# Start-up schedule reordered: first four weight units loaded, split and multiplied as two pairs, across the sync, scalar, vector and tensor queues

A Trainium2 kernel in raw Bass, reviewed for correctness before it was run.

## The reference

~~~python
import math
import jax, jax.numpy as jnp
from jax import lax
import numpy as np
D_MODEL = 1024
BATCH = 1
SEQ = 512
DEPTH = 1
CHUNK = 64
SSD_DIM = D_MODEL
SSD_HEAD_DIM = 64
SSD_HEADS = SSD_DIM // SSD_HEAD_DIM
SSD_NGROUPS = 2
SSD_STATE = 128
SSD_CONV = 4
POOL_DIM = D_MODEL
POOL_WINDOWS = (2, 4, 8, 16)
POOL_GROUPS = len(POOL_WINDOWS)
POOL_GROUP_DIM = POOL_DIM // POOL_GROUPS
MIX_DIM = SSD_DIM + POOL_DIM
CONV_DIM = SSD_DIM + 2 * SSD_NGROUPS * SSD_STATE
IN_DIM = SSD_DIM + CONV_DIM + SSD_HEADS + POOL_DIM
D_FF = 2816
NORM_EPS = 1e-6
kernel_name = "hybrid_ssd_pool_macaron_block"
def rms_norm(x, g):
    xf = x.astype(jnp.float32)
    y = xf * lax.rsqrt(jnp.mean(xf * xf, axis=-1, keepdims=True) + NORM_EPS)
    return (y * g.astype(jnp.float32)).astype(x.dtype)
def swiglu(h, w_gate, w_up, w_down):
    return (jax.nn.silu(h @ w_gate) * (h @ w_up)) @ w_down
def causal_depthwise_conv(u, w, b):
    c = u.shape[-1]
    y = lax.conv_general_dilated(
        u, w.astype(u.dtype)[:, None, :], window_strides=(1,),
        padding=[(SSD_CONV - 1, 0)], dimension_numbers=('NWC', 'WIO', 'NWC'),
        feature_group_count=c)
    return y + b.astype(u.dtype)
def ssd_chunked_scan(xh, dt, A, Bh, Ch):
    b, s, h, p = xh.shape
    n = Bh.shape[-1]
    c = s // CHUNK
    X = (xh * dt[..., None]).reshape(b, c, CHUNK, h, p)
    Bc = Bh.reshape(b, c, CHUNK, h, n)
    Cc = Ch.reshape(b, c, CHUNK, h, n)
    A_cs = jnp.cumsum((dt * A).reshape(b, c, CHUNK, h).transpose(0, 3, 1, 2), axis=-1)
    causal = jnp.tril(jnp.ones((CHUNK, CHUNK), dtype=bool))
    L = jnp.exp(jnp.where(causal, A_cs[..., :, None] - A_cs[..., None, :], -jnp.inf))
    y_diag = jnp.einsum('bclhn,bcshn,bhcls,bcshp->bclhp', Cc, Bc, L, X)
    decay_states = jnp.exp(A_cs[..., -1:] - A_cs)
    states = jnp.einsum('bclhn,bhcl,bclhp->bchpn', Bc, decay_states, X)
    chunk_decay = jnp.exp(A_cs[..., -1])
    def step(carry, inp):
        st, dec = inp
        return dec[..., None, None] * carry + st, carry
    _, prev = lax.scan(step, jnp.zeros((b, h, p, n), jnp.float32),
                       (states.transpose(1, 0, 2, 3, 4), chunk_decay.transpose(2, 0, 1)))
    prev = prev.transpose(1, 0, 2, 3, 4)
    y_off = jnp.einsum('bclhn,bchpn,bhcl->bclhp', Cc, prev, jnp.exp(A_cs))
    return (y_diag + y_off).reshape(b, s, h, p)
def ssd_group(z, xbc, dt_raw, conv_w, conv_b, dt_bias, a_log, d_skip, ssd_norm):
    b, s, _ = z.shape
    xbc = jax.nn.silu(causal_depthwise_conv(xbc, conv_w, conv_b)).astype(jnp.float32)
    gn = SSD_NGROUPS * SSD_STATE
    xs = xbc[..., :SSD_DIM].reshape(b, s, SSD_HEADS, SSD_HEAD_DIM)
    rep = SSD_HEADS // SSD_NGROUPS
    Bh = jnp.repeat(xbc[..., SSD_DIM:SSD_DIM + gn].reshape(b, s, SSD_NGROUPS, SSD_STATE), rep, axis=2)
    Ch = jnp.repeat(xbc[..., SSD_DIM + gn:].reshape(b, s, SSD_NGROUPS, SSD_STATE), rep, axis=2)
    dt = jax.nn.softplus(dt_raw.astype(jnp.float32) + dt_bias.astype(jnp.float32))
    A = -jnp.exp(a_log.astype(jnp.float32))
    y = ssd_chunked_scan(xs, dt, A, Bh, Ch) + d_skip.astype(jnp.float32)[:, None] * xs
    yg = (y.reshape(b, s, SSD_DIM) * jax.nn.silu(z.astype(jnp.float32))).reshape(b, s, SSD_NGROUPS, -1)
    yg = yg * lax.rsqrt(jnp.mean(yg * yg, axis=-1, keepdims=True) + NORM_EPS)
    return (yg.reshape(b, s, SSD_DIM) * ssd_norm.astype(jnp.float32)).astype(z.dtype)
def multiscale_pool_group(u, pool_w, pool_scale):
    b, s, _ = u.shape
    uf = u.astype(jnp.float32).reshape(b, s, POOL_GROUPS, POOL_GROUP_DIM)
    csp = jnp.pad(jnp.cumsum(uf, axis=1), ((0, 0), (1, 0), (0, 0), (0, 0)))
    t = jnp.arange(s)
    outs = []
    for gi, win in enumerate(POOL_WINDOWS):
        cg = csp[:, :, gi]
        lo = jnp.pad(cg[:, :s + 1 - win], ((0, 0), (win - 1, 0), (0, 0)))
        cnt = jnp.minimum(t + 1, win).astype(jnp.float32)[None, :, None]
        outs.append((cg[:, 1:] - lo) / cnt - uf[:, :, gi])
    pooled = jnp.stack(outs, axis=2)
    y = jnp.einsum('bsgc,gcd->bsgd', pooled, pool_w.astype(jnp.float32)).reshape(b, s, POOL_DIM)
    return (y * pool_scale.astype(jnp.float32)).astype(u.dtype)
def setup_inputs(seed: int = 0) -> dict:
    key = jax.random.key(seed)
    ks = jax.random.split(key, 24)
    f32 = jnp.float32
    def nrm(k, shape, scale):
        return jax.random.normal(k, shape, f32) * scale
    def gain(k, shape):
        return 1.0 + 0.05 * jax.random.normal(k, shape, f32)
    L = DEPTH
    dt0 = jnp.exp(jax.random.uniform(ks[9], (L, SSD_HEADS), f32) * (math.log(0.1) - math.log(1e-3)) + math.log(1e-3))
    dt_bias = dt0 + jnp.log(-jnp.expm1(-dt0))
    return {
        "x": jax.random.normal(ks[0], (BATCH, SEQ, D_MODEL), f32),
        "ffn1_norm": gain(ks[1], (L, D_MODEL)),
        "ffn1_w_gate": nrm(ks[2], (L, D_MODEL, D_FF), D_MODEL ** -0.5),
        "ffn1_w_up": nrm(ks[3], (L, D_MODEL, D_FF), D_MODEL ** -0.5),
        "ffn1_w_down": nrm(ks[4], (L, D_FF, D_MODEL), D_FF ** -0.5),
        "mix_norm": gain(ks[5], (L, D_MODEL)),
        "w_in": nrm(ks[6], (L, D_MODEL, IN_DIM), D_MODEL ** -0.5),
        "conv_w": nrm(ks[7], (L, SSD_CONV, CONV_DIM), SSD_CONV ** -0.5),
        "conv_b": nrm(ks[8], (L, CONV_DIM), 0.02),
        "dt_bias": dt_bias,
        "a_log": jnp.log(jax.random.uniform(ks[10], (L, SSD_HEADS), f32, 1.0, 16.0)),
        "d_skip": gain(ks[11], (L, SSD_HEADS)),
        "ssd_norm": gain(ks[12], (L, SSD_DIM)),
        "pool_w": nrm(ks[13], (L, POOL_GROUPS, POOL_GROUP_DIM, POOL_GROUP_DIM), POOL_GROUP_DIM ** -0.5),
        "pool_scale": gain(ks[14], (L, POOL_DIM)),
        "w_out": nrm(ks[15], (L, MIX_DIM, D_MODEL), MIX_DIM ** -0.5),
        "ffn2_norm": gain(ks[16], (L, D_MODEL)),
        "ffn2_w_gate": nrm(ks[17], (L, D_MODEL, D_FF), D_MODEL ** -0.5),
        "ffn2_w_up": nrm(ks[18], (L, D_MODEL, D_FF), D_MODEL ** -0.5),
        "ffn2_w_down": nrm(ks[19], (L, D_FF, D_MODEL), D_FF ** -0.5),
        "final_norm": gain(ks[20], (D_MODEL,)),
    }
def reference(x, ffn1_norm, ffn1_w_gate, ffn1_w_up, ffn1_w_down, mix_norm, w_in, conv_w, conv_b,
              dt_bias, a_log, d_skip, ssd_norm, pool_w, pool_scale, w_out, ffn2_norm,
              ffn2_w_gate, ffn2_w_up, ffn2_w_down, final_norm):
    for i in range(DEPTH):
        x = x + 0.5 * swiglu(rms_norm(x, ffn1_norm[i]), ffn1_w_gate[i], ffn1_w_up[i], ffn1_w_down[i])
        h = rms_norm(x, mix_norm[i])
        proj = h @ w_in[i]
        o1 = SSD_DIM
        o2 = o1 + CONV_DIM
        o3 = o2 + SSD_HEADS
        z, xbc, dt_raw, u = proj[..., :o1], proj[..., o1:o2], proj[..., o2:o3], proj[..., o3:]
        y_ssd = ssd_group(z, xbc, dt_raw, conv_w[i], conv_b[i], dt_bias[i], a_log[i], d_skip[i], ssd_norm[i])
        y_pool = multiscale_pool_group(u, pool_w[i], pool_scale[i])
        x = x + jnp.concatenate([y_ssd, y_pool], axis=-1) @ w_out[i]
        x = x + 0.5 * swiglu(rms_norm(x, ffn2_norm[i]), ffn2_w_gate[i], ffn2_w_up[i], ffn2_w_down[i])
    return rms_norm(x, final_norm)
_drawn_inputs = setup_inputs
def setup_inputs(seed=0):
    import zlib
    import numpy as np
    out = dict(_drawn_inputs(seed))
    spreads = {}
    factors = {'conv_b': 4.047, 'ffn2_norm': 3.817}
    for name, (base, spread) in spreads.items():
        noise = np.random.default_rng([zlib.crc32(name.encode()), seed]).standard_normal(out[name].shape)
        drawn = base * np.exp(spread * noise) if base else spread * noise
        out[name] = __import__('jax').numpy.asarray(drawn.astype(out[name].dtype))
    for name, factor in factors.items():
        out[name] = (out[name] * factor).astype(out[name].dtype)
    return out
~~~

## The kernel before

This version passed the check below.

Parts that the change does not touch are left out, as marked.

~~~python
from contextlib import ExitStack
import numpy as np
import concourse.bass as bass
from concourse import mybir
F32 = mybir.dt.float32
F32R = mybir.dt.float32r
ALU = mybir.AluOpType
ACT = mybir.ActivationFunctionType
P = 128
S = 512
D = 1024
DK = D // P
DFF = 2816
FT = DFF // P
EPS = 1e-6
HEADS = 16
HD = D // HEADS
GROUPS = 2
HG = HEADS // GROUPS
LOW = 32
SPLIT = LOW + HEADS
STATE = 128
CH = 128
NC = S // CH
HALF = S // 2
TAPS = 4
CONV = D + 2 * GROUPS * STATE
CT = CONV // P
WINDOWS = (2, 4, 8, 16)
PG = D // len(WINDOWS)
PAD = 16
RING = 4
UB = 8
DOWN = (6, 6, 5, 5)
DOWN0 = (0, 6, 12, 17)
LAST_BANK, LAST_TOKENS, LAST_STAT = (5, 1), (7, 3), (0, 2)
N_GU = 2 * FT
N_DOWN = 4 * DK
M_FFN1 = 0
M_MIX = N_GU + N_DOWN
U_DT = 0
U_CONV = 1
U_Z = U_CONV + CT
U_U = U_Z + DK
U_POOL = U_U + DK
U_OUTP = U_POOL + 2
U_OUTS = U_OUTP + DK
M_FFN2 = M_MIX + U_OUTS + DK
N_UNITS = M_FFN2 + N_GU + N_DOWN
CONV_ORDER = (8, 9, 10, 11, 0, 1, 2, 3, 4, 5, 6, 7)
R_N1, R_MIX, R_N2, R_CW, R_CB = 0, 8, 16, 24, 24 + TAPS * CT
R_SSDN = R_CB + CT
R_PS = R_SSDN + DK
R_ALL = R_PS + DK
POOL_BANKS = (1, 0, 2, 3, 4, 5, 6, 7)
SCRATCH = ("dt", "b0", "b1", "acs", "col", "x0", "x1", "x2", "x3", "state00", "state01", "state02",
           "x4", "x5", "x6", "x7", "state10", "state11", "state12", "stat0", "stat1")
SC = {name: i for i, name in enumerate(SCRATCH)}
U_ORDER = (6, 7, 4, 5, 2, 3, 0, 1)
SPLIT_AT = (12, 14, 15)
def cols(tile):
    return slice(tile * S, (tile + 1) * S) if isinstance(tile, int) else bass.ds(tile * S, S)
def block(tile):
    return slice(tile * P, (tile + 1) * P) if isinstance(tile, int) else bass.ds(tile * P, P)
def one(i):
    return slice(i, i + 1) if isinstance(i, int) else bass.ds(i, 1)
def build(nc, t, out):
    with ExitStack() as ctx:
        def sb(name, shape, dt=F32):
            return ctx.enter_context(nc.sbuf_tensor(name, shape, dt))
        def sem(name):
            return ctx.enter_context(nc.semaphore(name))
        raw = sb("w_raw", [P, RING, UB, P])
        whi = sb("w_hi_part", [P, RING, UB, P], F32R)
        wlo = sb("w_lo_part", [P, RING, UB, P], F32R)
        xT = sb("xT", [P, DK * S])
        xghi = sb("xghi", [P, DK * S], F32R)
# ... lines 78 to 95 left out
        KB = 1024
# ... lines 97 to 145 left out
        PB = [ctx.enter_context(nc.psum_tensor(f"bank{i}", [P, S], F32)) for i in range(8)]
        landed = [sem(f"landed{i}") for i in range(RING)]
        w_hi, w_lo = sem("w_hi"), sem("w_lo")
        unit_done = sem("unit_done")
# ... lines 150 to 182 left out
        tstat, tstd, trstd = sem("tstat"), sem("tstd"), sem("trstd")
        half_landed = [sem(f"half_landed{i}") for i in range(RING)]
        first_hi, first_lo = sem("first_hi"), sem("first_lo")
        in_sq, in_inv, in_diags = sem("in_sq"), sem("in_inv"), sem("in_diags")
        out_even, out_odd = sem("out_even"), sem("out_odd")
        dve_own = sem("dve_own")
        wg = [w[0].rearrange("(k p) f -> p k f", p=P) for w in (t["ffn1_w_gate"], t["ffn2_w_gate"])]
        wu = [w[0].rearrange("(k p) f -> p k f", p=P) for w in (t["ffn1_w_up"], t["ffn2_w_up"])]
        wd = [w[0].rearrange("(k p) f -> p k f", p=P) for w in (t["ffn1_w_down"], t["ffn2_w_down"])]
        w_in = t["w_in"][0].rearrange("(k p) f -> p k f", p=P)
# ... lines 193 to 201 left out
        def half(h):
            return slice(h * HALF, (h + 1) * HALF)
        def doublings(i):
            return U_ORDER[i] // 2 + 1
        def pool_output(engine, q):
            if q % 4 == 3:
                engine.wait_ge(unit_done, M_MIX + U_POOL + q // 4 + 1)
            else:
                engine.wait_ge(pool_mm, q + 1 - (q + 1) // 4)
        blk = ctx.enter_context(nc.Block())
        @blk.sync
        def _(sp):
            def fetch(m, i, src, blocks=UB, width=P):
                sp.wait_ge(w_hi, i * RING + (m - RING + 1))
                sp.wait_ge(w_lo, i * RING + (m - RING + 1))
                dst = raw[:, slot(m), 0:blocks, :]
                if width != P:
                    dst = raw[:, slot(m), :, :].rearrange("p (g c) n -> p g (c n)", c=width // P)
                sp.dma_start(dst, src).then_inc(landed[slot(m)], 16)
            def ffn_fetch(f, m0):
                def gate_up(i):
                    for j in range(4):
                        w = (wg, wu)[j % 2][f]
                        c = i * (2 * P) + (j // 2) * P
                        c = slice(c, c + P) if isinstance(c, int) else bass.ds(c, P)
                        fetch(m0 + j, i, w[:, :, c])
                if f:
                    gate_up(0)
                with sp.Fori(1, FT // 2) as i:
                    gate_up(i)
                with sp.Fori(0, DK) as i:
                    for j in range(4):
                        fetch(m0 + N_GU + j, i, wd[f][:, DOWN0[j]:DOWN0[j] + DOWN[j], block(i)], DOWN[j])
            rows = ((t["ffn1_norm"], R_N1), (t["mix_norm"], R_MIX), (t["ffn2_norm"], R_N2),
                    (t["ssd_norm"], R_SSDN), (t["pool_scale"], R_PS), (t["conv_b"], R_CB))
            def row(a, r, landing):
                v = a[0].rearrange("(k p) -> k p", p=P)
                sp.dma_start(prow[r:r + v.shape[0], :], v).then_inc(landing, 16)
            row(*rows[0], norm_landed)
            for lo in (0, UB // 2):
                ks = slice(lo, lo + UB // 2)
                for m in range(RING):
                    w = (wg, wu)[m % 2][0]
                    landing = half_landed[m] if lo == 0 else landed[m]
                    sp.dma_start(raw[:, m, ks, :], w[:, ks, block(m // 2)]).then_inc(landing, 16)
            for a, r in rows[1:]:
                row(a, r, par_landed)
            sp.dma_start(prow[R_CW:R_CW + TAPS * CT, :],
                         t["conv_w"][0].rearrange("w (k p) -> (w k) p", p=P)).then_inc(par_landed, 16)
            ffn_fetch(0, M_FFN1)
            sp.dma_start(dt_bias[:, :], t["dt_bias"][0].rearrange("(h a) -> h a", a=1)).then_inc(alog_landed, 16)
            sp.dma_start(a_exp[:, :], t["a_log"][0].partition_broadcast(P)).then_inc(alog_landed, 16)
            sp.dma_start(skip_row[:, :], t["d_skip"][0].partition_broadcast(P)).then_inc(alog_landed, 16)
            m = M_MIX
            fetch(m + U_DT, 0, w_in[:, :, T0:T0 + P])
            for i, tile in enumerate(CONV_ORDER):
                fetch(m + U_CONV + i, 0, w_in[:, :, C0 + tile * P:C0 + (tile + 1) * P])
            for i in range(DK):
                fetch(m + U_Z + i, 0, w_in[:, :, Z0 + i * P:Z0 + (i + 1) * P])
            for i, tile in enumerate(U_ORDER):
                fetch(m + U_U + i, 0, w_in[:, :, V0 + tile * P:V0 + (tile + 1) * P])
            for i in range(2):
                fetch(m + U_POOL + i, 0, pool_w[:, 4 - 4 * i:8 - 4 * i, :], width=PG)
            for i in range(DK):
                fetch(m + U_OUTP + i, 0, w_out[:, DK:2 * DK, block(i)])
            for i in range(DK):
                fetch(m + U_OUTS + i, 0, w_out[:, 0:DK, block(i)])
            ffn_fetch(1, M_FFN2)
            for c in range(NC):
                sp.wait_ge((out_even, out_odd)[c % 2], c // 2 + 1)
                sp.dma_start(out[0, block(c), :], xtok[:, c, :]).then_inc(out_landed, 16)
            sp.wait_ge(out_landed, 16 * NC)
        @blk.gpsimd
        def _(pool):
# ... lines 276 to 338 left out
            for h in range(HEADS):
                if h < 4:
                    state_input(4 + h)
                if h >= DK:
# ... lines 343 to 347 left out
                    for step in range(doublings(i)):
                        add = pool.tensor_tensor(conv[:, step % 2, PAD:], src[:, PAD:],
                                                 src[:, PAD - shift:PAD + S - shift], ALU.add)
                        if step < doublings(i) - 1:
                            sums += 1
                            add.then_inc(pool_own, 1)
                            pool.wait_ge(pool_own, sums)
                        else:
                            add.then_inc(win_ready, 1)
                        src, shift = conv[:, step % 2, :], 2 * shift
# ... lines 358 to 371 left out
        def _(act):
            def convert(m, i=0):
                act.wait_ge(landed[slot(m)], use(m, i))
                if not (isinstance(i, int) and m + RING * i < RING):
                    act.wait_ge(unit_done, i * RING + (m - RING + 1))
                act.activation(whi[:, slot(m)], raw[:, slot(m)], ACT.Copy).then_inc(w_hi, 1)
            def norm_hi(p, d, gain):
                act.wait_ge(x_ready, d + (DK * p + 1))
# ... lines 380 to 387 left out
                act.wait_ge(stat_ready, p + 1)
                act.activation(sq[:, 0, :], PB[6][:, :], ACT.Sqrt, bias=eps[:, 0:1], scale=1.0 / D).then_inc(std_ready, 1)
            def gate_up(f, m0, i, split=0):
                for j in range(4):
                    e, hidden = j // 2, i * 2 + (FT * f + j // 2)
                    if j % 2 == 0:
                        act.wait_ge(g_scaled, hidden + 1)
                        act.activation(gsilu[:, e, :], gscaled[:, e, :], ACT.Silu).then_inc(g_silu, 1)
                    else:
                        act.wait_ge(act_ready, hidden + 1)
                        act.activation(acthi[:, cols(i * 2 + e)], act32[:, e, :], ACT.Copy).then_inc(act_hi, 1)
                    if j >= split:
                        convert(m0 + j + RING, i)
            for i in range(DK // 2):
                two = slice(2 * i * P, 2 * (i + 1) * P)
                act.dma_start(xload[:, :, two],
                              t["x"][0, :, two].rearrange("(c p) f -> p c f", p=P)).then_inc(x_landed[i], 16)
            act.wait_ge(par_T, 1)
            act.activation(par[:, 0:DK], PB[7][:, 0:DK], ACT.Copy).then_inc(par_ready, 1)
            act.wait_ge(consts, 4)
            act.wait_ge(par_ready, 1)
            def first_hi_half(m, h):
                act.wait_ge((half_landed, landed)[h][m], 16)
                ks = slice(h * (UB // 2), (h + 1) * (UB // 2))
                act.activation(whi[:, m, ks], raw[:, m, ks], ACT.Copy).then_inc((first_hi, w_hi)[h], 1)
            def tile_hi(d):
                norm_hi(0, d, R_N1)
            tile_hi(0)
            first_hi_half(0, 0)
            tile_hi(1)
            for m in (1, 2):
                first_hi_half(m, 0)
            for d in (2, 3):
                tile_hi(d)
            first_hi_half(3, 0)
            for d in (4, 5):
                tile_hi(d)
            for m in (0, 1):
                first_hi_half(m, 1)
            for d in (6, 7):
                tile_hi(d)
            for m in (2, 3):
                first_hi_half(m, 1)
            for c in range(NC):
                act.activation(in_sq_out[:, c, :], xload[:, c, :], ACT.Square,
                               accum_out=in_rms[:, 0, c:c + 1]).then_inc(in_sq, 1)
            act.wait_ge(in_sq, NC)
            act.activation(in_rms[:, 0, :], in_rms[:, 0, :], ACT.Sqrt, bias=eps[:, 0:1],
                           scale=1.0 / D).then_inc(std_ready, 1)
            act.wait_ge(par_T, 2)
            act.activation(par[:, DK:], PB[7][:, DK:R_ALL], ACT.Copy).then_inc(par_ready, 1)
            for m in (RING, RING + 1):
                convert(m)
            gate_up(0, M_FFN1, 0, split=2)
            with act.Fori(1, FT // 2) as i:
                gate_up(0, M_FFN1, i)
            with act.Fori(0, DK // 2) as i:
                for e in range(2):
                    for j in range(4):
                        if j == 3:
                            square(1, i * 2 + e, e, xT[:, cols(i * 2 + e)])
                            norm_hi(1, i * 2 + e, R_MIX)
                        convert(N_GU + 4 * e + j + RING, i * 2)
            M = M_MIX
            rms(1)
            convert(M + U_DT + RING)
            def silu(i):
                tile = CONV_ORDER[i]
                dst = (xsT[:, cols(tile)] if tile < DK else
                       bT[:, tile - DK, :] if tile < DK + GROUPS else cT[:, tile - DK - GROUPS, :])
                act.wait_ge(conv_sum, i + 1)
                act.activation(dst, conv[:, i % 2, PAD:], ACT.Silu).then_inc(silu_done, 1)
# ... lines 460 to 493 left out
            def split_hi(i):
                if i == 3:
                    pool_output(act, 1)
                elif i == 2:
                    act.wait_ge(a_bc, HEADS)
                else:
                    act.wait_ge(y_done, DK)
                for k in range(2):
# ... lines 502 to 552 left out
            def down(i, last=False):
                for e in range(1 if last else 2):
                    for j in range(4):
                        convert(M_FFN2 + N_GU + 4 * e + j + RING, i * 2)
# ... lines 557 to 562 left out
            for h in range(2):
                act.wait_ge(half_ready, h + 1)
                act.activation(sq[:, 1, half(h)], xnew[:, 1, half(h)], ACT.Square).then_inc(half_sq, 1)
                two = slice(2 * h, 2 * h + 2)
                act.wait_ge(tstat, h + 1)
                act.activation(tok_rms[:, 0, two], PB[LAST_STAT[h]][:, 0:2], ACT.Sqrt,
# ... lines 569 to 574 left out
        def _(dve):
# ... lines 576 to 580 left out
            def convert(m, i=0):
                dve.wait_ge(w_hi, i * RING + (m + 1))
                dve.tensor_tensor(wlo[:, slot(m)], raw[:, slot(m)], whi[:, slot(m)].bitcast(F32),
                                  ALU.subtract).then_inc(w_lo, 1)
            def norm_lo(p, d, gain):
                dve.wait_ge(xg_hi, d + (DK * p + 1))
                dve.scalar_tensor_tensor(out=xglo[:, cols(d)], in0=xT[:, cols(d)], scalar=par[:, one(d + gain)],
# ... lines 588 to 590 left out
                dve.wait_ge(std_ready, p + 1)
                dve.reciprocal(rstd[:, :], sq[:, 0, :]).then_inc(rstd_ready, 1)
                dve.wait_ge(rstd_ready, p + 1)
            def gate_up(f, m0, i, split=0):
                for j in range(4):
                    e, hidden = j // 2, i * 2 + (FT * f + j // 2)
                    dve.wait_ge(unit_done, i * RING + (m0 + j + 1))
                    if j % 2 == 0:
                        dve.tensor_tensor(gscaled[:, e, :], PB[j][:, :], rstd[:, :], ALU.mult).then_inc(g_scaled, 1)
                    else:
                        dve.wait_ge(g_r, hidden + 1)
                        dve.tensor_tensor(act32[:, e, :], PB[j][:, :], gsilu[:, e, :], ALU.mult).then_inc(act_ready, 1)
                        dve.wait_ge(act_hi, hidden + 1)
                        dve.tensor_tensor(actlo[:, cols(i * 2 + e)], act32[:, e, :],
                                          acthi[:, cols(i * 2 + e)].bitcast(F32), ALU.subtract).then_inc(act_lo, 1)
                    if j >= split:
                        convert(m0 + j + RING, i)
            def move(d):
                dve.wait_ge(x_in, d + 1)
                dve.tensor_copy(xT[:, cols(d)], PB[4 + d % 4][:, :]).then_inc(x_ready, 1)
            def first_lo_half(m, h):
                dve.wait_ge((first_hi, w_hi)[h], m + 1)
                ks = slice(h * (UB // 2), (h + 1) * (UB // 2))
                dve.tensor_tensor(wlo[:, m, ks], raw[:, m, ks], whi[:, m, ks].bitcast(F32),
                                  ALU.subtract).then_inc((first_lo, w_lo)[h], 1)
            for d in (0, 1):
                move(d)
            first_lo_half(0, 0)
            for d in (0, 1):
                norm_lo(0, d, R_N1)
            first_lo_half(1, 0)
            for d in (2, 3):
                move(d)
            for m in (2, 3):
                first_lo_half(m, 0)
            for d in (2, 3):
                norm_lo(0, d, R_N1)
            for d in (4, 5, 6, 7):
                move(d)
            for m in (0, 1):
                first_lo_half(m, 1)
            for d in (4, 5, 6, 7):
                norm_lo(0, d, R_N1)
            for m in (2, 3):
                first_lo_half(m, 1)
            dve.wait_ge(std_ready, 1)
            dve.reciprocal(in_rms[:, 1, :], in_rms[:, 0, :]).then_inc(in_inv, 1)
            dve.wait_ge(in_inv, 1)
            for c in range(NC):
                dve.tensor_scalar(in_diag[:, block(c)], ident[:, :], in_rms[:, 1, c:c + 1], None,
                                  ALU.mult).then_inc(in_diags, 1)
            dve.wait_ge(stat_ready, 1)
            dve.tensor_copy(rstd[:, :], PB[6][:, :]).then_inc(rstd_ready, 1)
            dve.wait_ge(rstd_ready, 1)
            for m in (RING, RING + 1):
                convert(m)
            gate_up(0, M_FFN1, 0, split=2)
            with dve.Fori(1, FT // 2) as i:
                gate_up(0, M_FFN1, i)
            with dve.Fori(0, DK // 2) as i:
                for e in range(2):
                    for j in range(4):
                        d = i * 2 + e
                        if j == 3:
                            dve.wait_ge(unit_done, i * 8 + (N_GU + 4 * e + 4))
                            dve.scalar_tensor_tensor(out=xT[:, cols(d)], in0=PB[4 + e][:, :], scalar=0.5,
                                                     in1=xT[:, cols(d)], op0=ALU.mult, op1=ALU.add).then_inc(x_ready, 1)
                            norm_lo(1, d, R_MIX)
                        convert(N_GU + 4 * e + j + RING, i * 2)
            M = M_MIX
            def scratch(n):
                dve.wait_ge(scr_ready, n + 1)
# ... lines 663 to 694 left out
            def state(g, c):
                n = SC[f"state{g}{c}"]
                bank = scratch(n)
                if c == 0:
                    dve.tensor_copy(prev[:, g, 0, :], bank[:, :]).then_inc(scr_read, 1)
                else:
                    if c == 1:
                        dve.wait_ge(decay_ready, 2)
# ... lines 703 to 707 left out
            def difference(h):
# ... lines 709 to 711 left out
                for c in range(NC):
                    exponent = dve.tensor_scalar(ebuf[:, h % 2, block(c)], PB[4 + h % 2][:, block(c)],
                                                 sm3("acs")[:, c, h:h + 1], 0.0, ALU.subtract, ALU.min)
                exponent.then_inc(d_ready, 1)
# ... lines 716 to 749 left out
            for e in range(2):
                rows = slice(e * HD, (e + 1) * HD)
                link(dve.tensor_copy(skip_col[rows, :], pairs[rows, :, e]))
            dve.wait_ge(pads, 2)
            dve.wait_ge(consts, 4 + PAD)
            for i, tile in enumerate(CONV_ORDER):
# ... lines 756 to 767 left out
                for tap in range(1, TAPS - 1):
# ... lines 769 to 773 left out
                    if tap < TAPS - 2:
                        link(stt)
                    else:
                        stt.then_inc(conv_done, 1)
                if m == 2:
# ... lines 779 to 788 left out
                if m == 7:
                    dve.wait_ge(acs_hi, 1)
                    low = slice(LOW, SPLIT)
                    dve.tensor_tensor(acs_split[low, :], acsT[low, :], acs_split[low, :].bitcast(F32),
                                      ALU.subtract).then_inc(acs_lo, 1)
# ... lines 794 to 875 left out
            with dve.Fori(0, 2) as i:
                for j in range(4):
                    d = i * 4 + j
                    dve.wait_ge(unit_done, d + (M + U_OUTS + 1))
                    dve.tensor_tensor(xT[:, cols(d)], PB[4 + j % 2][:, :], xT[:, cols(d)], ALU.add).then_inc(x_ready, 1)
                    norm_lo(2, d, R_N2)
                    convert(M + U_OUTS + j + RING, i)
            inverse(2)
# ... lines 884 to 886 left out
            def tokens(d, e):
                dve.wait_ge(tok_ready, d + 1)
                dve.tensor_tensor(xtok[:, :, block(d)], PB[6 + e][:, :].rearrange("p (c f) -> p c f", c=NC),
                                  gain_out[:, block(d)].unsqueeze(1).to_broadcast([P, NC, P]), ALU.mult).then_inc(tok_read, 1)
            def down(i, last=False):
                for e in range(1 if last else 2):
                    d = i * 2 + e
                    for j in range(4):
# ... lines 895 to 912 left out
            for h in range(2):
                dve.wait_ge(half_done, h + 1)
                dve.scalar_tensor_tensor(out=xnew[:, 1, half(h)], in0=PB[LAST_BANK[h]][:, 0:HALF], scalar=0.5,
                                         in1=xT[:, d * S + h * HALF:d * S + (h + 1) * HALF],
                                         op0=ALU.mult, op1=ALU.add).then_inc(half_ready, 1)
                two = slice(2 * h, 2 * h + 2)
                dve.wait_ge(half_tok, h + 1)
                dve.tensor_tensor(xtok[:, two, block(d)],
                                  PB[LAST_TOKENS[h]][:, 0:HALF].rearrange("p (c f) -> p c f", c=2),
                                  gain_out[:, block(d)].unsqueeze(1).to_broadcast([P, 2, P]), ALU.mult).then_inc(tok_read, 1)
                dve.wait_ge(tstd, h + 1)
                dve.reciprocal(tok_rms[:, 1, two], tok_rms[:, 0, two]).then_inc(trstd, 1)
# ... lines 925 to 929 left out
        def _(pe):
            def products(bank, m, i, blocks, hi, lo, k0, first=True, last=True, ready=None,
                         order=None, midway=None, width=P):
                pe.wait_ge(w_hi, i * RING + (m + 1))
                pe.wait_ge(w_lo, i * RING + (m + 1))
                s = slot(m)
                for n, k in enumerate(order or range(blocks)):
                    if midway and n == blocks // 2:
                        midway()
                    if ready:
                        pe.wait_ge(ready[0], ready[1] + n + 1)
                    h, l = hi[:, cols(k0 + k)], lo[:, cols(k0 + k)]
                    w, wl = whi[:, s, k, 0:width], wlo[:, s, k, 0:width]
                    pe.matmul(bank, w, h, start=first and n == 0, stop=False)
# ... lines 944 to 949 left out
            def gate_up(f, m0, i):
                first = isinstance(i, int)
                for j in range(4):
                    if not first:
                        pe.wait_ge((g_scaled, act_ready)[j % 2], i * 2 + (FT * f + j // 2 - 1))
                    products(PB[j][:, :], m0 + j, i, UB, xghi, xglo, 0,
                             ready=(xg_lo, DK * 2 * f) if first and j == 0 else None)
                    if first and j == 0:
                        stat(2 * f)
            def down(f, m0, i, behind=None, tiles=2):
                for e in range(tiles):
                    d = i * 2 + e
                    for j in range(4):
                        if j == 0:
                            if isinstance(i, int) and i == 0:
                                pe.wait_ge(x_ready, DK * (2 * f + 1))
                            else:
                                pe.wait_ge(x_ready, d + (DK * (2 * f + 1) - 1))
                        pe.wait_ge(act_lo, FT * f + DOWN0[j] + DOWN[j])
# ... lines 969 to 972 left out
            pe.wait_ge(consts, 4)
            pe.wait_ge(norm_landed, 16)
            pe.transpose(PB[7][:, 0:DK], prow[0:DK, :], ident[0:DK, 0:DK]).then_inc(par_T, 1)
            def x_tile(d):
                pe.wait_ge(x_landed[d // 2], 16)
                if d == 3:
                    pe.wait_ge(par_ready, 1)
                if d >= 4:
                    pe.wait_ge(x_ready, d - 3)
                for c in range(NC):
                    mm = pe.transpose(PB[4 + d % 4][:, block(c)], xload[:, c, block(d)], ident[:, :])
                mm.then_inc(x_in, 1)
            def part(m, *ks):
                bank = PB[m][:, :]
                h = ks[0] // (UB // 2)
                pe.wait_ge((first_hi, w_hi)[h], m + 1)
                for k in ks:
                    pe.wait_ge(xg_hi, k + 1)
                    pe.matmul(bank, whi[:, m, k, :], xghi[:, cols(k)], start=k == 0, stop=False)
                for k in ks:
                    pe.wait_ge(xg_lo, k + 1)
                    pe.matmul(bank, whi[:, m, k, :], xglo[:, cols(k)], start=False, stop=False)
                pe.wait_ge((first_lo, w_lo)[h], m + 1)
                for k in ks:
                    mm = pe.matmul(bank, wlo[:, m, k, :], xghi[:, cols(k)], start=False, stop=k == DK - 1)
                if ks[-1] == DK - 1:
                    mm.then_inc(unit_done, 1)
            for d in (0, 1):
                x_tile(d)
            for m in (0, 1):
                part(m, 0, 1)
            for d in (2, 3):
                x_tile(d)
            for m in (2, 3):
                part(m, 0, 1)
            for d in (4, 5):
                x_tile(d)
            for m in (0, 1):
                part(m, 2, 3)
            for d in (6, 7):
                x_tile(d)
            for m in (2, 3):
                part(m, 2, 3)
            part(0, 4, 5, 6, 7)
            pe.wait_ge(par_landed, 16 * 6)
            pe.wait_ge(x_ready, DK)
            pe.transpose(PB[7][:, 0:R_ALL], prow[0:R_ALL, :], ident[0:R_ALL, 0:R_ALL]).then_inc(par_T, 1)
            part(1, 4, 5, 6, 7)
            pe.wait_ge(in_diags, NC)
            pe.matmul(PB[6][:, :], ones[:, :], in_diag[:, :], start=True, stop=True).then_inc(stat_ready, 1)
            for m in (2, 3):
                part(m, 4, 5, 6, 7)
            with pe.Fori(1, FT // 2) as i:
                gate_up(0, M_FFN1, i)
            down(0, M_FFN1, 0)
            with pe.Fori(1, DK // 2) as i:
                down(0, M_FFN1, i)
            M = M_MIX
            def scratch(n):
                if n >= 2:
                    pe.wait_ge(scr_read, n - 1)
                return PB[2 + n % 2]
            def project(m, ready=None, midway=None):
                if m >= 2:
                    pe.wait_ge(proj_read, m - 1)
                products(PB[m % 2][:, :], M + m, 0, UB, xghi, xglo, 0, ready=ready, midway=midway)
            def chunks_to_tokens(bank, src, width=P, off=0, rows=P):
                for c in range(NC):
                    mm = pe.transpose(bank[:, off + c * width:off + (c + 1) * width], src[:, block(c)],
                                      ident[0:rows, 0:rows])
                return mm
            def x_to_tokens(j):
                pe.wait_ge(silu_done, 4 + j + 1)
                chunks_to_tokens(scratch(SC[f"x{j}"]), xsT[:, cols(j)]).then_inc(scr_ready, 1)
            def state_products(g, c):
                pe.wait_ge(xst_ready, 4 * (g + 1))
                pe.matmul(scratch(SC[f"state{g}{c}"])[:, :].rearrange("p (j f) -> p j f", j=4), btok[:, g, block(c)],
                          xst[:, :, c, :], start=True, stop=True).then_inc(scr_ready, 1)
            def decay_rows(h):
                if h < 2:
                    pe.wait_ge(gm_ready, h + 1)
                else:
                    pe.wait_ge(ea_ready, h - 1)
                pe.matmul(PB[4 + h % 2][:, :], sel[:, h, :], acs_split[:, :], start=True, stop=True).then_inc(a_bc, 1)
            def scan(tile):
# ... lines 1058 to 1062 left out
                for c in range(NC):
                    for e in range(2):
                        rows = slice(e * HD, (e + 1) * HD)
                        mm = pe.matmul(PB[6 + tile % 2][rows, block(c)], xdt[:, tile, c, rows], ebuf[:, e, block(c)],
                                       start=True, stop=c == 0)
                    for e in range(2 if c else 0):
                        rows = slice(e * HD, (e + 1) * HD)
                        q = (2 * tile + e) % HG * HD
                        mm = pe.matmul(PB[6 + tile % 2][rows, block(c)], prev[:, g, c - 1, q:q + HD],
                                       cbuf[:, e, block(c)], start=False, stop=True)
                mm.then_inc(y_done, 2)
            def first_states():
                state_products(0, 0)
                state_products(0, 1)
            products(PB[U_DT][0:HEADS, :], M + U_DT, 0, UB, xghi, xglo, 0, ready=(xg_lo, DK), width=HEADS)
            stat(1)
            for i in range(CT):
                m = U_CONV + i
                if m == 12:
                    pe.wait_ge(acs_lo, 1)
                    pe.wait_ge(sel_ready, 1)
                    decay_rows(0)
                project(m, midway=first_states if m == 12 else None)
                if m == 2:
                    pe.wait_ge(dt_fm_ready, 1)
# ... lines 1088 to 1091 left out
                if m == 5:
                    pe.wait_ge(a_ready, 1)
                    bank = scratch(SC["acs"])
                    for c in range(NC):
                        mm = pe.matmul(bank[0:SPLIT, block(c)], a2[:, c, :], causal[:, :], start=True, stop=True)
                    mm.then_inc(scr_ready, 1)
                if m == 7:
# ... lines 1099 to 1104 left out
                if m == 10:
                    for g in range(GROUPS):
                        for c in range(NC):
                            mm = pe.matmul(PB[4 + g][:, block(c)], bT[:, g, block(c)], cT[:, g, block(c)],
                                           start=True, stop=True)
                        mm.then_inc(g_mm, 1)
# ... lines 1111 to 1125 left out
            for g in range(4):
# ... lines 1127 to 1130 left out
                pe.wait_ge(sp_lo, 2 * g + 2)
                hi, lo = splits[g]
                for d in range(2):
                    q = 2 * g + d
# ... lines 1135 to 1138 left out
                    for k in range(2):
                        b = (1 - g % 2) * 4 + 2 * k + d
                        pe.matmul(bank, whi[:, slot(m), b, :], hi[k][:, :], start=k == 0, stop=False)
                        pe.matmul(bank, whi[:, slot(m), b, :], lo[k][:, :], start=False, stop=False)
                        mm = pe.matmul(bank, wlo[:, slot(m), b, :], hi[k][:, :], start=False, stop=k == 1)
                    mm.then_inc(unit_done if q % 4 == 3 else pool_mm, 1)
            for d in range(DK):
                if d >= 2:
                    pe.wait_ge(proj_read, U_POOL + d - 1)
                products(PB[(U_OUTP + d) % 2][:, :], M + U_OUTP + d, 0, UB, xghi, xglo, 0,
                         ready=(pool_lo, 0) if d == 0 else None, order=U_ORDER if d == 0 else None)
                if d == 3:
                    for g in range(GROUPS):
# ... lines 1152 to 1154 left out
            with pe.Fori(0, 2) as i:
                for j in range(4):
                    d = i * 4 + j
                    pe.wait_ge(x_ready, d + (2 * DK - 1))
                    products(PB[4 + j % 2][:, :], M + U_OUTS + j, i, UB, mixhi, mixlo, 0,
                             ready=(mix_lo, 0) if j == 0 else None)
            gate_up(1, M_FFN2, 0)
            with pe.Fori(1, FT // 2) as i:
                gate_up(1, M_FFN2, i)
            def to_tokens(d, e):
# ... lines 1165 to 1167 left out
                for c in range(NC):
                    mm = pe.transpose(PB[6 + e][:, block(c)], xnew[:, e, block(c)], ident[:, :])
                mm.then_inc(tok_ready, 1)
            down(1, M_FFN2, 0, to_tokens)
# ... lines 1172 to 1174 left out
            def finish(h):
                pe.wait_ge(half_ready, h + 1)
                for c in range(2):
                    mm = pe.transpose(PB[LAST_TOKENS[h]][:, block(c)], xnew[:, 1, block(2 * h + c)], ident[:, :])
                mm.then_inc(half_tok, 1)
                pe.wait_ge(sum_own, sums_before(3) + DK)
                pe.wait_ge(half_sq, h + 1)
                for c in range(2):
                    total = PB[LAST_STAT[h]][:, c:c + 1]
                    pe.matmul(total, sumsq[:, block(2 * h + c)], ones[:, 0:1], start=True, stop=False)
                    mm = pe.matmul(total, sq[:, 1, block(2 * h + c)], ones[:, 0:1], start=False, stop=True)
                mm.then_inc(tstat, 1)
            pe.wait_ge(x_ready, 4 * DK - 2)
            pe.wait_ge(tok_read, DK - 2)
            for h in range(2):
                for j in range(4):
# ... lines 1191 to 1193 left out
                    for k in range(DOWN[j]):
                        t0 = (DOWN0[j] + k) * S + h * HALF
                        hi, lo = acthi[:, t0:t0 + HALF], actlo[:, t0:t0 + HALF]
                        bank = PB[LAST_BANK[h]][:, 0:HALF]
                        first, last = j == 0 and k == 0, j == 3 and k == DOWN[3] - 1
                        pe.matmul(bank, whi[:, slot(m), k, :], hi, start=first, stop=False)
                        pe.matmul(bank, whi[:, slot(m), k, :], lo, start=False, stop=False)
                        mm = pe.matmul(bank, wlo[:, slot(m), k, :], hi, start=False, stop=last)
                    if j == 0:
# ... lines 1203 to 1208 left out
_INS = ["x", "ffn1_norm", "ffn1_w_gate", "ffn1_w_up", "ffn1_w_down", "mix_norm", "w_in", "conv_w", "conv_b",
        "dt_bias", "a_log", "d_skip", "ssd_norm", "pool_w", "pool_scale", "w_out", "ffn2_norm",
        "ffn2_w_gate", "ffn2_w_up", "ffn2_w_down", "final_norm"]
def kernel(**inputs):
# ... lines 1213 to 1216 left out
    for name in _INS:
        a = np.ascontiguousarray(inputs[name])
        arrays["in_" + name] = a
        aps[name] = nc.dram_tensor("in_" + name, a.shape, mybir.dt.from_np(a.dtype), kind="ExternalInput").ap()
    out = nc.dram_tensor("out", (1, S, D), F32, kind="ExternalOutput").ap()
# ... lines 1222 to 1224 left out
~~~

## The change

The start of the first FFN is rearranged so that units 0 and 1, one gate and up pair, are loaded and split in full before units 2 and 3. The tensor engine then consumes each pair of transposed x tiles against units 0 and 1 as soon as the pair exists, and runs units 2 and 3 over all eight tiles afterwards. The weight DMAs, the hi conversions on ScalarE and the lo conversions on VectorE follow the same order. The first gate and up results are therefore ready earlier, and PE needs less weight data in the opening microseconds.

~~~diff
--- before.py
+++ after.py
@@ -237,14 +237,15 @@
             def row(a, r, landing):
                 v = a[0].rearrange("(k p) -> k p", p=P)
                 sp.dma_start(prow[r:r + v.shape[0], :], v).then_inc(landing, 16)
             row(*rows[0], norm_landed)
-            for lo in (0, UB // 2):
-                ks = slice(lo, lo + UB // 2)
-                for m in range(RING):
-                    w = (wg, wu)[m % 2][0]
-                    landing = half_landed[m] if lo == 0 else landed[m]
-                    sp.dma_start(raw[:, m, ks, :], w[:, ks, block(m // 2)]).then_inc(landing, 16)
+            for pair in (0, 2):
+                for lo in (0, UB // 2):
+                    ks = slice(lo, lo + UB // 2)
+                    for m in (pair, pair + 1):
+                        w = (wg, wu)[m % 2][0]
+                        landing = half_landed[m] if lo == 0 else landed[m]
+                        sp.dma_start(raw[:, m, ks, :], w[:, ks, block(m // 2)]).then_inc(landing, 16)
             for a, r in rows[1:]:
                 row(a, r, par_landed)
             sp.dma_start(prow[R_CW:R_CW + TAPS * CT, :],
                          t["conv_w"][0].rearrange("w (k p) -> (w k) p", p=P)).then_inc(par_landed, 16)
@@ -411,24 +412,21 @@
                 ks = slice(h * (UB // 2), (h + 1) * (UB // 2))
                 act.activation(whi[:, m, ks], raw[:, m, ks], ACT.Copy).then_inc((first_hi, w_hi)[h], 1)
             def tile_hi(d):
                 norm_hi(0, d, R_N1)
-            tile_hi(0)
-            first_hi_half(0, 0)
-            tile_hi(1)
-            for m in (1, 2):
+            for d in (0, 1):
+                tile_hi(d)
+            for m in (0, 1):
                 first_hi_half(m, 0)
             for d in (2, 3):
                 tile_hi(d)
-            first_hi_half(3, 0)
-            for d in (4, 5):
-                tile_hi(d)
             for m in (0, 1):
                 first_hi_half(m, 1)
-            for d in (6, 7):
+            for d in (4, 5, 6, 7):
                 tile_hi(d)
             for m in (2, 3):
-                first_hi_half(m, 1)
+                for h in range(2):
+                    first_hi_half(m, h)
             for c in range(NC):
                 act.activation(in_sq_out[:, c, :], xload[:, c, :], ACT.Square,
                                accum_out=in_rms[:, 0, c:c + 1]).then_inc(in_sq, 1)
             act.wait_ge(in_sq, NC)
@@ -614,26 +612,26 @@
                 dve.tensor_tensor(wlo[:, m, ks], raw[:, m, ks], whi[:, m, ks].bitcast(F32),
                                   ALU.subtract).then_inc((first_lo, w_lo)[h], 1)
             for d in (0, 1):
                 move(d)
-            first_lo_half(0, 0)
             for d in (0, 1):
                 norm_lo(0, d, R_N1)
-            first_lo_half(1, 0)
+            for m in (0, 1):
+                first_lo_half(m, 0)
             for d in (2, 3):
                 move(d)
-            for m in (2, 3):
-                first_lo_half(m, 0)
             for d in (2, 3):
                 norm_lo(0, d, R_N1)
-            for d in (4, 5, 6, 7):
-                move(d)
             for m in (0, 1):
                 first_lo_half(m, 1)
-            for d in (4, 5, 6, 7):
-                norm_lo(0, d, R_N1)
+            for pair in ((4, 5), (6, 7)):
+                for d in pair:
+                    move(d)
+                for d in pair:
+                    norm_lo(0, d, R_N1)
             for m in (2, 3):
-                first_lo_half(m, 1)
+                for h in range(2):
+                    first_lo_half(m, h)
             dve.wait_ge(std_ready, 1)
             dve.reciprocal(in_rms[:, 1, :], in_rms[:, 0, :]).then_inc(in_inv, 1)
             dve.wait_ge(in_inv, 1)
             for c in range(NC):
@@ -996,33 +994,22 @@
                 for k in ks:
                     mm = pe.matmul(bank, wlo[:, m, k, :], xghi[:, cols(k)], start=False, stop=k == DK - 1)
                 if ks[-1] == DK - 1:
                     mm.then_inc(unit_done, 1)
-            for d in (0, 1):
-                x_tile(d)
-            for m in (0, 1):
-                part(m, 0, 1)
-            for d in (2, 3):
-                x_tile(d)
-            for m in (2, 3):
-                part(m, 0, 1)
-            for d in (4, 5):
-                x_tile(d)
-            for m in (0, 1):
-                part(m, 2, 3)
-            for d in (6, 7):
-                x_tile(d)
-            for m in (2, 3):
-                part(m, 2, 3)
-            part(0, 4, 5, 6, 7)
+            for k in (0, 2, 4, 6):
+                for d in (k, k + 1):
+                    x_tile(d)
+                for m in (0, 1):
+                    part(m, k, k + 1)
             pe.wait_ge(par_landed, 16 * 6)
             pe.wait_ge(x_ready, DK)
             pe.transpose(PB[7][:, 0:R_ALL], prow[0:R_ALL, :], ident[0:R_ALL, 0:R_ALL]).then_inc(par_T, 1)
-            part(1, 4, 5, 6, 7)
+            part(2, 0, 1, 2, 3)
+            part(2, 4, 5, 6, 7)
             pe.wait_ge(in_diags, NC)
             pe.matmul(PB[6][:, :], ones[:, :], in_diag[:, :], start=True, stop=True).then_inc(stat_ready, 1)
-            for m in (2, 3):
-                part(m, 4, 5, 6, 7)
+            part(3, 0, 1, 2, 3)
+            part(3, 4, 5, 6, 7)
             with pe.Fori(1, FT // 2) as i:
                 gate_up(0, M_FFN1, i)
             down(0, M_FFN1, 0)
             with pe.Fori(1, DK // 2) as i:
~~~

## The check

The check is the build for the chip, then a run in the instruction-level simulator with its race detector on. The run must end, and the outputs must be finite and agree with the reference within bounds. The ways it can end:

A. it passes
B. a data race: two accesses to the same memory (SBUF, PSUM or DRAM) that nothing orders, a PSUM bank conflict among them
C. a semaphore race: a wait that different increments can meet, or an increment or clear that is not ordered with a wait and can change what the wait sees
D. deadlock or hang: instructions wait on each other for ever, whether the build finds the cycle, the simulator stops, or the run times out
E. NaN or inf turns up in an output or on the way
F. wrong values: finite, but they differ from the reference by more than the check allows
G. a read of memory that was never written or still holds another tile's data, or an access out of bounds
H. the build refuses the kernel: no space, an operand or instruction that the hardware rules do not allow, or a check of the builder such as low-precision accumulation
I. the chip stops the program with an error

## The review, before the run

The arithmetic helpers are unchanged. Only issue order on four queues moves, so the risks are a wait that lost its meaning, a cycle between engines, and a bank or slot reused early.

**Meaning of the counts.** `first_hi_half` and `first_lo_half` increment `(first_hi, w_hi)[h]` and `(first_lo, w_lo)[h]`, and readers wait for `m + 1`. This needs each half's increments in the order m = 0, 1, 2, 3.
- ScalarE issues (0,0) (1,0) (0,1) (1,1) (2,0) (2,1) (3,0) (3,1). Half 0 counts 0,1,2,3 and half 1 counts 0,1,2,3.
- VectorE issues the same sequence.
- For every m, half 0 precedes half 1, so `w_hi >= m+1` still covers the whole unit. `fetch` for unit 4 waits for `w_hi` and `w_lo` at 1, and both halves of raw slot 0 have been read by then.
- Covering earlier instructions by a later one on the same queue is already relied on, for example in `exponent.then_inc(d_ready, 1)`.

**DMA.** Each `half_landed[m]` and `landed[m]` still gets exactly one 16 from this phase. The next DMA on `landed[0]` is issued only after the first one's consumer, so two never share the count in flight.

**Cycle search.**
- PE: x_tile 0,1 feed VectorE `move` 0,1 and ScalarE `tile_hi` 0,1. Then come `norm_lo` 0,1 and `first_lo` (0,0),(1,0), and `part(0,0,1)` and `part(1,0,1)` run.
- x_tile 2,3 need only `x_landed[1]` and, for tile 3, `par_ready`. `part(·,2,3)` has h = 0 and needs `first_lo` at 2 at most.
- VectorE next waits for `w_hi` 1 and 2. ScalarE supplies these after `tile_hi(3)`, waiting only on DMA.
- x_tile 4..7 need `x_ready` 1..4, already met. VectorE `move` 4,5 then `norm_lo` 4,5 need ScalarE `tile_hi` 4,5, which need `x_ready` 5 and 6. PE `part(·,4,5)` then frees x_tile 6,7. With all four moves left ahead of `norm_lo` 4 this would have been a cycle, because x_tile 6 now sits behind `part(1,4,5)`. The `for pair in ((4, 5), (6, 7))` loop avoids it.
- `part(2,…)` and `part(3,…)` need counts 3 and 4, produced after tile 7 with no wait on PE.
- `in_diags` needs `std_ready`, which needs the ScalarE squares; neither waits on PE work still to come. VectorE waits for `stat_ready` only after `first_lo(3,1)`.

**PSUM.**
- Banks 0 and 1 accumulate in turn with transposes in banks 4..7, all different banks. `start=k == 0` fires once per bank and `stop` falls at k = 7.
- Bank 7: `d == 3` still waits for `par_ready`, and the second parameter transpose waits for `x_ready` at DK.
- Bank 6: the same wait covers `move(6)` before the statistics matmul.
- VectorE reads bank 0 after `unit_done` 1. PE rewrites it only after `g_scaled` 1.

**unit_done.** The increments come from `part(0,6,7)`, `part(1,6,7)`, `part(2,4..7)` and `part(3,4..7)`, giving 1 to 4 in unit order. ScalarE `convert(4..7)` waits for 1..4 before overwriting a slot, so no live `whi` is lost. VectorE's `wlo` follows through `w_hi`.

**Statistics moved behind unit 2.** `unit_done` 3 no longer implies that the `in_diag` read is over. VectorE itself waits for `stat_ready` before any FFN work, and ScalarE waits for `g_scaled`, so FFN scratch writes that might share that space are still ordered. PE's reads of `xload` end before `unit_done` 1.

**Same-engine reads after writes.** `norm_lo(d)` reads the `xT` that `move(d)` wrote. It waits for `xg_hi`, and ScalarE raised that after `x_ready`, so the pair is ordered.

**Python names.** The new `pair`, `k` and `h` loops shadow nothing visible.

**Numerics.** Only the order of fp32 partial sums can differ. The products, and the lo·lo term left out as before, are the same.

Least trusted place: the 4..7 stretch across PE, VectorE and ScalarE, together with the hidden memory overlays of `xload`, `in_sq_out` and `in_diag`. The former traces clean. For the latter, every visible later writer remains ordered.

Chances: A 94, B 2, C 0.5, D 1.5, E 0.3, F 0.7, G 0.5, H 0.4, I 0.1.
Forecast: A

## The result

The version passed the check. It also gave the right result on a Trainium2 chip.

## An earlier try

An earlier version of this change deadlocked:

~~~text
DeadlockException: Deadlock detected!
simulate(): machine quiescent with 38 timeline(s) still parked — deadlock:
  core 0 I-145: parked on SemWait { wait: SyncWait { sync_type: semaphore, id: 104, ant_name: Some("w_hi"), wait_mode: sem_ge_reg, wait_value: None, wait_reg: Some("SP_tmp_142") }, receive_overhead_ns: 0 }
  core 0 I-1678: parked on SemWait { wait: SyncWait { sync_type: semaphore, id: 118, ant_name: Some("x_in"), wait_mode: sem_ge_imm, wait_value: Some(7), wait_reg: None }, receive_overhead_ns: 7 }
  core 0 I-1680: parked on DeviceAcquire { device: Engine { engine: DVE, component: WAIT_STAGE }, role: OTHER, parts: DeviceParts { mask: 65535, mode: 0 } }
  core 0 I-1682: parked on DeviceAcquire { device: Engine { engine: DVE, component: WAIT_STAGE }, role: OTHER, parts: DeviceParts { mask: 65535, mode: 0 } }
  core 0 I-1684: parked on DeviceAcquire { device: Engine { engine: DVE, component: WAIT_STAGE }, role: OTHER, parts: DeviceParts { mask: 65535, mode: 0 } }
  core 0 I-1686: parked on DeviceAcquire { device: Engine { engine: DVE, component: WAIT_STAGE }, role: OTHER, parts: DeviceParts { mask: 65535, mode: 0 } }
[cut]
~~~

From that version to this one:

~~~diff
--- before.py
+++ after.py
@@ -617,22 +617,23 @@
                 norm_lo(0, d, R_N1)
             for m in (0, 1):
                 first_lo_half(m, 0)
             for d in (2, 3):
                 move(d)
             for d in (2, 3):
                 norm_lo(0, d, R_N1)
             for m in (0, 1):
                 first_lo_half(m, 1)
-            for d in (4, 5, 6, 7):
-                move(d)
-            for d in (4, 5, 6, 7):
-                norm_lo(0, d, R_N1)
+            for pair in ((4, 5), (6, 7)):
+                for d in pair:
+                    move(d)
+                for d in pair:
+                    norm_lo(0, d, R_N1)
             for m in (2, 3):
                 for h in range(2):
                     first_lo_half(m, h)
             dve.wait_ge(std_ready, 1)
             dve.reciprocal(in_rms[:, 1, :], in_rms[:, 0, :]).then_inc(in_inv, 1)
             dve.wait_ge(in_inv, 1)
             for c in range(NC):
                 dve.tensor_scalar(in_diag[:, block(c)], ident[:, :], in_rms[:, 1, c:c + 1], None,
                                   ALU.mult).then_inc(in_diags, 1)
~~~

## Which parts matter

Each of these was run through the same check:

- the change without its part at lines 241 to 246 (from `for lo in (0, UB // 2):`) of the kernel before: passed the check
- the change without its part at lines 415 to 418 (from `tile_hi(0)`) of the kernel before: failed with a data race ("RaceCondition: Single-core race (core 0) / READ(w_hi_part) without proper synchronization with prior op WRITE(w_hi_part) which is Activation instruction #19, but this READ is only synchronized with Activation instructions through #18. / Prior Instruction I-794 : ACT Activation wait:S[half_landed2]>=16 out=[dt.float32r@w_hi_part_set+2048:[[4096, 128], [1, 512]]] in=[dt.float32@w_raw_set+2048:[[4096, 128], [1, 512]], 0, 1, 0] func=ActivationFunctionType.Copy  update:S[first_hi]++1")
- the change without its part at lines 422 to 430 (from `first_hi_half(3, 0)`) of the kernel before: deadlocked ("DeadlockException: Deadlock detected! / simulate(): machine quiescent with 30 timeline(s) still parked — deadlock: /   core 0 I-131: parked on SemWait { wait: SyncWait { sync_type: semaphore, id: 104, ant_name: Some("w_hi"), wait_mode: sem_ge_reg, wait_value: None, wait_reg: Some("SP_tmp_128") }, receive_overhead_ns: 0 }")

## Why

The change reorders work within four in-order queues, so two things must survive. Each semaphore count must still mean the unit its readers take it to mean. No two queues may each hold what the other needs next.

**Tiles 4 to 7, PE against VectorE.**
- On PE, `for k in (0, 2, 4, 6)` puts x_tile 4 and 5 first, then `part(0, 4, 5)` and `part(1, 4, 5)`, then x_tile 6.
- `part(0, 4, 5)` waits `pe.wait_ge(xg_lo, k + 1)`, that is 5, which `norm_lo` of tile 4 raises.
- On VectorE, `for pair in ((4, 5), (6, 7))` puts that `norm_lo` before `move(6)`, so the count arrives.
- The earlier try had all four moves ahead of `norm_lo` 4. There `move(6)` waited for `x_in` at 7, which x_tile 6 raises, and x_tile 6 sat behind `part(0, 4, 5)` on PE. That part in turn waited for the `norm_lo` behind `move(6)`.
- The tool shows a wait on `x_in` with `wait_value: Some(7)`. By `dve.wait_ge(x_in, d + 1)` that is `move(6)`. The diff to this version changes only this place, so the run decides it.

**Second halves of units 0 and 1, ScalarE against VectorE.**
- VectorE has `first_lo_half(0, 1)`, which waits for `w_hi` at 1, before `move(4)`.
- ScalarE has `first_hi_half(0, 1)` after tile 3 and before `tile_hi(4)`, so it depends only on `landed[0]` and on earlier ScalarE work.
- The run without lines 422 to 430 put `tile_hi(4)` first. That instruction waits for `x_ready` at 5, from `move(4)`, which stands behind `first_lo_half(0, 1)`. This run deadlocked.
- Its printed line names only SP waiting on `w_hi`. The ScalarE and VectorE cycle is read from the code and explains why `w_hi` stays at 0. That version also never issues half (2,0), so `first_hi` could only reach 3. The cycle comes before that matters.

**Each half converted once, in order of m.**
- Waits such as `dve.wait_ge((first_hi, w_hi)[h], m + 1)` count increments. The count stands for the unit only if half 0 goes 0,1,2,3 and half 1 does too. The new ScalarE list satisfies both.
- The run without lines 415 to 418 kept the old `for m in (1, 2):` and the new final loop, so (2,0) ran twice. A wait for `first_hi` at 3 is met by the first write and does not cover the second.
- The reported write starts at offset 2048 of a 4096-element row, which is slot 2, blocks 0 to 3, and waits on `half_landed2`. That matches the repeated half.
- In the same version the second write would also raise the count to 4 before unit 3's half existed. No report shows that effect.

**DMA order.** The run without the sync part passed. Every half has its own `half_landed[m]` or `landed[m]`, so readers wait for their own data whatever the issue order.

**Half chosen by `h = ks[0] // (UB // 2)`.** Every call stays within one half. Units 2 and 3 are called as `0, 1, 2, 3` and `4, 5, 6, 7`. One call over all eight blocks would wait only for the first half's counts (not run).

**Slot and bank reuse.** `unit_done` rises in unit order 0 to 3, so `convert` of units 4 to 7, waiting for 1 to 4, cannot overwrite a live slot. `pe.wait_ge(x_ready, DK)` keeps the later writes of banks 6 and 7 behind the moves.

**Not settled.** No run left out the PE part or a VectorE part alone, except as the earlier try does. Memory overlays in omitted lines are vouched for by the pass and the chip result, not by the printed code. No timing is shown.

## On a chip

The Trainium skill's page "VectorE: DVE Perf Modes" says consecutive VectorE instructions without a semaphore can read stale data. By the code, `norm_lo` reading what `move` wrote is ordered through `xg_hi`. Here the version also gave the right result on a Trainium2 chip, though one right result does not measure the margin of each wait.

## The review in hindsight

The forecast was right. The deciding step was tracing tiles 4 to 7 across three queues: "With all four moves left ahead of `norm_lo` 4 this would have been a cycle, because x_tile 6 now sits behind `part(1,4,5)`." The earlier try deadlocked with exactly those four moves in front, waiting for `x_in` at 7.

Two other steps match the runs with parts left out. Writing out the sequence of halves showed that each count is raised once per unit, in order; repeating (2,0) gave the data race. Noting that ScalarE supplies `w_hi` 1 and 2 "after `tile_hi(3)`, waiting only on DMA" closed the place where the other variant deadlocked.

The sentence holds as written, since `part(1,4,5)` stands directly ahead of x_tile 6. The first PE instruction to block in that cycle is earlier, in `part(0,4,5)`, which already waits for `xg_lo` at 5.

## What to carry to other kernels

When work is reordered across in-order queues, list each queue's new sequence side by side and, for every wait, check that the instruction raising the count does not stand behind something that needs the waiter. Reordering one queue can force a matching reorder in another: here PE's pairwise order needed `norm_lo` of tiles 4 and 5 ahead of `move(6)` on VectorE. Where a count stands for an item number, check that each item raises it exactly once and in order, because a repeated item lets a wait pass too early. Where each DMA piece has a semaphore of its own, as here, its readers' waits keep their meaning when the issue order changes; reuse of the destination and any waits ahead of the DMA on its queue still have to be checked.
